# Row-tiled float32r GLA decay projection with replicated rank-16 columns, and fp32 row sums for the head norms

A Trainium2 kernel in Tile, reviewed for correctness before it was run.

## The reference

~~~python
import math
import jax
import jax.numpy as jnp
from jax import lax
import numpy as np
D_MODEL = 1024
BATCH = 1
SEQ = 512
DEPTH = 2
CHUNK = 64
EPS = 1e-6
GLA_HEADS = 4
GLA_DK = D_MODEL // 8
GLA_DV = D_MODEL // 4
GLA_RANK = 16
GLA_TAU = 16.0
MLSTM_HEADS = 4
MLSTM_DK = D_MODEL // 8
MLSTM_DV = D_MODEL // 4
MLSTM_CONV = 4
SSD_HEAD_DIM = 64
SSD_INNER = D_MODEL
SSD_HEADS = SSD_INNER // SSD_HEAD_DIM
SSD_GROUPS = 2
SSD_STATE = 128
SSD_CONV = 4
D_FF = 2816
FFN_CONV = 3
N_BRANCH = 3
GLA_QK = GLA_HEADS * GLA_DK
GLA_V = GLA_HEADS * GLA_DV
MLSTM_QK = MLSTM_HEADS * MLSTM_DK
MLSTM_V = MLSTM_HEADS * MLSTM_DV
SSD_BC = SSD_GROUPS * SSD_STATE
SSD_CONV_DIM = SSD_INNER + 2 * SSD_BC
IN_SIZES = (GLA_QK, GLA_QK, GLA_V, GLA_RANK, GLA_V, 2 * MLSTM_QK, MLSTM_V, MLSTM_HEADS, MLSTM_HEADS, MLSTM_V, SSD_INNER, SSD_CONV_DIM, SSD_HEADS, N_BRANCH * D_MODEL)
D_IN = sum(IN_SIZES)
SPLIT_POINTS = tuple(int(s) for s in np.cumsum(IN_SIZES)[:-1])
kernel_name = 'hybrid_gla_mlstm_ssd_convffn'
def rmsnorm(x, g):
    xf = x.astype(jnp.float32)
    y = xf * lax.rsqrt(jnp.mean(xf * xf, axis=-1, keepdims=True) + EPS)
    return (y * g).astype(x.dtype)
def group_rmsnorm(x, g, n_groups):
    bsz, t, w = x.shape
    xf = x.astype(jnp.float32).reshape(bsz, t, n_groups, w // n_groups)
    y = xf * lax.rsqrt(jnp.mean(xf * xf, axis=-1, keepdims=True) + EPS)
    return (y.reshape(bsz, t, w) * g).astype(x.dtype)
def causal_dwconv(x, w, b):
    k = w.shape[0]
    y = lax.conv_general_dilated(x, w[:, None, :], window_strides=(1,), padding=[(k - 1, 0)],
                                 dimension_numbers=('NWC', 'WIO', 'NWC'), feature_group_count=x.shape[-1])
    return y + b
def heads(x, n):
    return x.reshape(x.shape[:-1] + (n, -1))
def to_chunks(x):
    bsz, t = x.shape[:2]
    x = x.reshape((bsz, t // CHUNK, CHUNK) + x.shape[2:])
    return jnp.moveaxis(x, 3, 1)
def from_chunks(y):
    y = jnp.moveaxis(y, 1, 3)
    return y.reshape((y.shape[0], y.shape[1] * y.shape[2]) + y.shape[3:])
def causal_mask():
    return jnp.tril(jnp.ones((CHUNK, CHUNK), dtype=bool))
def chunk_scan(d_state, decay):
    def step(s, inp):
        d_n, dec_n = inp
        return dec_n * s + d_n, s
    s0 = jnp.zeros_like(d_state[:, :, 0])
    _, s_prev = lax.scan(step, s0, (jnp.moveaxis(d_state, 2, 0), jnp.moveaxis(decay, 2, 0)))
    return jnp.moveaxis(s_prev, 0, 2)
def gla(q, k, v, log_a):
    out_dtype = q.dtype
    f32 = jnp.float32
    q = to_chunks(q.astype(f32)) * (GLA_DK ** -0.5)
    k = to_chunks(k.astype(f32))
    v = to_chunks(v.astype(f32))
    b = jnp.cumsum(to_chunks(log_a), axis=3)
    b_last = b[:, :, :, -1:, :]
    q_dec = q * jnp.exp(b)
    scores = jnp.einsum('bhncd,bhnsd->bhncs', q_dec, k * jnp.exp(-b))
    scores = jnp.where(causal_mask(), scores, 0.0)
    o = jnp.einsum('bhncs,bhnsv->bhncv', scores, v)
    d_state = jnp.einsum('bhncd,bhncv->bhndv', k * jnp.exp(b_last - b), v)
    s_prev = chunk_scan(d_state, jnp.exp(jnp.swapaxes(b_last, -1, -2)))
    o = o + jnp.einsum('bhncd,bhndv->bhncv', q_dec, s_prev)
    return from_chunks(o).astype(out_dtype)
def mlstm(q, k, v, i_pre, f_pre):
    out_dtype = q.dtype
    f32 = jnp.float32
    q = to_chunks(q.astype(f32))
    k = to_chunks(k.astype(f32)) * (MLSTM_DK ** -0.5)
    v = to_chunks(v.astype(f32))
    ig = to_chunks(i_pre)
    b = jnp.cumsum(to_chunks(jax.nn.log_sigmoid(f_pre)), axis=-1)
    b_last = b[..., -1]
    a = b_last[..., None] - b + ig
    m_loc = jnp.max(a, axis=-1)
    w = jnp.exp(a - m_loc[..., None])
    d_c = jnp.einsum('bhnc,bhncd,bhncv->bhndv', w, k, v)
    d_n = jnp.einsum('bhnc,bhncd->bhnd', w, k)
    def step(carry, inp):
        c, n, m = carry
        dc_i, dn_i, mloc_i, bl_i = inp
        m_new = jnp.maximum(bl_i + m, mloc_i)
        s_old = jnp.exp(bl_i + m - m_new)
        s_new = jnp.exp(mloc_i - m_new)
        c_new = s_old[..., None, None] * c + s_new[..., None, None] * dc_i
        n_new = s_old[..., None] * n + s_new[..., None] * dn_i
        return (c_new, n_new, m_new), (c, n, m)
    init = (jnp.zeros_like(d_c[:, :, 0]), jnp.zeros_like(d_n[:, :, 0]), jnp.zeros_like(m_loc[:, :, 0]))
    xs = (jnp.moveaxis(d_c, 2, 0), jnp.moveaxis(d_n, 2, 0), jnp.moveaxis(m_loc, 2, 0), jnp.moveaxis(b_last, 2, 0))
    _, (c_prev, n_prev, m_prev) = lax.scan(step, init, xs)
    c_prev = jnp.moveaxis(c_prev, 0, 2)
    n_prev = jnp.moveaxis(n_prev, 0, 2)
    m_prev = jnp.moveaxis(m_prev, 0, 2)
    log_d = jnp.where(causal_mask(), b[..., :, None] - b[..., None, :] + ig[..., None, :], -jnp.inf)
    m_inter = b + m_prev[..., None]
    m_t = jnp.maximum(m_inter, jnp.max(log_d, axis=-1))
    wts = jnp.einsum('bhncd,bhnsd->bhncs', q, k) * jnp.exp(log_d - m_t[..., None])
    s_inter = jnp.exp(m_inter - m_t)
    num = jnp.einsum('bhncs,bhnsv->bhncv', wts, v) + s_inter[..., None] * jnp.einsum('bhncd,bhndv->bhncv', q, c_prev)
    den = jnp.sum(wts, axis=-1) + s_inter * jnp.einsum('bhncd,bhnd->bhnc', q, n_prev)
    h = num / jnp.maximum(jnp.abs(den), jnp.exp(-m_t))[..., None]
    return from_chunks(h).astype(out_dtype)
def ssd(x, dt, a_neg, b_in, c_in):
    out_dtype = x.dtype
    f32 = jnp.float32
    bsz = x.shape[0]
    j = SSD_HEADS // SSD_GROUPS
    xc = to_chunks(x.astype(f32))
    nc = xc.shape[2]
    xc = xc.reshape(bsz, SSD_GROUPS, j, nc, CHUNK, SSD_HEAD_DIM)
    bc = to_chunks(b_in.astype(f32))
    cc = to_chunks(c_in.astype(f32))
    dtc = to_chunks(dt).reshape(bsz, SSD_GROUPS, j, nc, CHUNK)
    b = jnp.cumsum(dtc * a_neg.reshape(SSD_GROUPS, j)[None, :, :, None, None], axis=-1)
    b_last = b[..., -1]
    cb = jnp.einsum('bgncz,bgnsz->bgncs', cc, bc)
    decay = jnp.exp(jnp.where(causal_mask(), b[..., :, None] - b[..., None, :], -jnp.inf))
    mix = cb[:, :, None] * decay * dtc[..., None, :]
    y = jnp.einsum('bgjncs,bgjnsp->bgjncp', mix, xc)
    w = jnp.exp(b_last[..., None] - b) * dtc
    d_state = jnp.einsum('bgjnc,bgncz,bgjncp->bgjnzp', w, bc, xc)
    d_state = d_state.reshape(bsz, SSD_HEADS, nc, SSD_STATE, SSD_HEAD_DIM)
    s_prev = chunk_scan(d_state, jnp.exp(b_last).reshape(bsz, SSD_HEADS, nc, 1, 1))
    s_prev = s_prev.reshape(bsz, SSD_GROUPS, j, nc, SSD_STATE, SSD_HEAD_DIM)
    y = y + jnp.einsum('bgncz,bgjnzp->bgjncp', cc, s_prev) * jnp.exp(b)[..., None]
    y = y.reshape(bsz, SSD_HEADS, nc, CHUNK, SSD_HEAD_DIM)
    return from_chunks(y).astype(out_dtype)
def mixer_layer(u, w_in, gla_wa, gla_ba, gla_norm, mlstm_conv_w, mlstm_conv_b, mlstm_bi, mlstm_bf, mlstm_norm,
                ssd_conv_w, ssd_conv_b, ssd_dt_bias, ssd_a_log, ssd_d, ssd_norm, gate_b, w_branch, w_out):
    f32 = jnp.float32
    bsz, t, _ = u.shape
    proj = u @ w_in
    (gq, gk, gv, ga, gg, mqk, mv, mi, mf, mo, sz, sxbc, sdt, gates) = jnp.split(proj, SPLIT_POINTS, axis=-1)
    log_a = jax.nn.log_sigmoid((ga @ gla_wa + gla_ba).astype(f32)) / GLA_TAU
    o_gla = gla(heads(gq, GLA_HEADS), heads(gk, GLA_HEADS), heads(gv, GLA_HEADS), heads(log_a, GLA_HEADS))
    y_gla = group_rmsnorm(o_gla.reshape(bsz, t, GLA_V), gla_norm, GLA_HEADS) * jax.nn.silu(gg)
    mqk = jax.nn.silu(causal_dwconv(mqk, mlstm_conv_w, mlstm_conv_b))
    mq, mk = jnp.split(mqk, 2, axis=-1)
    o_m = mlstm(heads(mq, MLSTM_HEADS), heads(mk, MLSTM_HEADS), heads(mv, MLSTM_HEADS),
                (mi + mlstm_bi).astype(f32), (mf + mlstm_bf).astype(f32))
    y_m = group_rmsnorm(o_m.reshape(bsz, t, MLSTM_V), mlstm_norm, MLSTM_HEADS) * jax.nn.sigmoid(mo)
    xbc = jax.nn.silu(causal_dwconv(sxbc, ssd_conv_w, ssd_conv_b))
    sx, sb, sc = jnp.split(xbc, [SSD_INNER, SSD_INNER + SSD_BC], axis=-1)
    dt = jax.nn.softplus((sdt + ssd_dt_bias).astype(f32))
    a_neg = -jnp.exp(ssd_a_log.astype(f32))
    xh = heads(sx, SSD_HEADS)
    y = ssd(xh, dt, a_neg, heads(sb, SSD_GROUPS), heads(sc, SSD_GROUPS))
    y = (y + ssd_d[:, None] * xh).reshape(bsz, t, SSD_INNER) * jax.nn.silu(sz)
    y_s = group_rmsnorm(y, ssd_norm, SSD_GROUPS)
    ys = jnp.stack([y_gla, y_m, y_s], axis=2)
    z = jnp.einsum('btkw,kwd->btkd', ys, w_branch)
    g = jax.nn.sigmoid(gates + gate_b).reshape(bsz, t, N_BRANCH, D_MODEL)
    return jnp.sum(g * z, axis=2) @ w_out
def conv_ffn(u, w_up, conv_w, conv_b, w_down):
    a = causal_dwconv(u @ w_up, conv_w, conv_b)
    gate, val = jnp.split(a, 2, axis=-1)
    return (jax.nn.silu(gate) * val) @ w_down
def setup_inputs(seed: int = 0) -> dict:
    key = jax.random.key(seed)
    ks = jax.random.split(key, 32)
    f32 = jnp.float32
    L = DEPTH
    res_scale = (2.0 * L) ** -0.5
    def nrm(k, shape, scale):
        return jax.random.normal(k, shape, f32) * scale
    dt0 = jnp.exp(jax.random.uniform(ks[15], (L, SSD_HEADS), f32, math.log(1e-3), math.log(1e-1)))
    return {
        'x': nrm(ks[0], (BATCH, SEQ, D_MODEL), 1.0),
        'norm_mix': 1.0 + nrm(ks[1], (L, D_MODEL), 0.02),
        'w_in': nrm(ks[2], (L, D_MODEL, D_IN), D_MODEL ** -0.5),
        'gla_wa': nrm(ks[3], (L, GLA_RANK, GLA_QK), GLA_RANK ** -0.5),
        'gla_ba': nrm(ks[4], (L, GLA_QK), 0.1),
        'gla_norm': 1.0 + nrm(ks[5], (L, GLA_V), 0.02),
        'mlstm_conv_w': nrm(ks[6], (L, MLSTM_CONV, 2 * MLSTM_QK), MLSTM_CONV ** -0.5),
        'mlstm_conv_b': nrm(ks[7], (L, 2 * MLSTM_QK), 0.02),
        'mlstm_bi': nrm(ks[8], (L, MLSTM_HEADS), 0.1),
        'mlstm_bf': jnp.linspace(3.0, 6.0, MLSTM_HEADS, dtype=f32)[None, :] + nrm(ks[9], (L, MLSTM_HEADS), 0.1),
        'mlstm_norm': 1.0 + nrm(ks[10], (L, MLSTM_V), 0.02),
        'ssd_conv_w': nrm(ks[11], (L, SSD_CONV, SSD_CONV_DIM), SSD_CONV ** -0.5),
        'ssd_conv_b': nrm(ks[12], (L, SSD_CONV_DIM), 0.02),
        'ssd_dt_bias': dt0 + jnp.log(-jnp.expm1(-dt0)),
        'ssd_a_log': jnp.log(jax.random.uniform(ks[13], (L, SSD_HEADS), f32, 1.0, 16.0)),
        'ssd_d': 1.0 + nrm(ks[14], (L, SSD_HEADS), 0.1),
        'ssd_norm': 1.0 + nrm(ks[16], (L, SSD_INNER), 0.02),
        'gate_b': nrm(ks[17], (L, N_BRANCH * D_MODEL), 0.1),
        'w_branch': nrm(ks[18], (L, N_BRANCH, D_MODEL, D_MODEL), D_MODEL ** -0.5),
        'w_out': nrm(ks[19], (L, D_MODEL, D_MODEL), D_MODEL ** -0.5 * res_scale),
        'norm_ffn': 1.0 + nrm(ks[20], (L, D_MODEL), 0.02),
        'w_up': nrm(ks[21], (L, D_MODEL, 2 * D_FF), D_MODEL ** -0.5),
        'ffn_conv_w': nrm(ks[22], (L, FFN_CONV, 2 * D_FF), FFN_CONV ** -0.5),
        'ffn_conv_b': nrm(ks[23], (L, 2 * D_FF), 0.02),
        'w_down': nrm(ks[24], (L, D_FF, D_MODEL), D_FF ** -0.5 * res_scale),
        'norm_final': 1.0 + nrm(ks[25], (D_MODEL,), 0.02),
    }
def reference(x, norm_mix, w_in, gla_wa, gla_ba, gla_norm, mlstm_conv_w, mlstm_conv_b, mlstm_bi, mlstm_bf,
              mlstm_norm, ssd_conv_w, ssd_conv_b, ssd_dt_bias, ssd_a_log, ssd_d, ssd_norm, gate_b, w_branch,
              w_out, norm_ffn, w_up, ffn_conv_w, ffn_conv_b, w_down, norm_final):
    h = x
    for l in range(DEPTH):
        h = h + mixer_layer(rmsnorm(h, norm_mix[l]), w_in[l], gla_wa[l], gla_ba[l], gla_norm[l],
                            mlstm_conv_w[l], mlstm_conv_b[l], mlstm_bi[l], mlstm_bf[l], mlstm_norm[l],
                            ssd_conv_w[l], ssd_conv_b[l], ssd_dt_bias[l], ssd_a_log[l], ssd_d[l], ssd_norm[l],
                            gate_b[l], w_branch[l], w_out[l])
        h = h + conv_ffn(rmsnorm(h, norm_ffn[l]), w_up[l], ffn_conv_w[l], ffn_conv_b[l], w_down[l])
    return rmsnorm(h, norm_final)
_drawn_inputs = setup_inputs
def setup_inputs(seed=0):
    import zlib
    import numpy as np
    out = dict(_drawn_inputs(seed))
    spreads = {}
    factors = {'norm_mix': 3.229,
     'gla_ba': 5.625,
     'gla_norm': 8.0,
     'mlstm_conv_b': 62.3,
     'mlstm_bi': 64.0,
     'mlstm_norm': 42.337,
     'ssd_conv_b': 5.352,
     'ssd_norm': 25.889,
     'gate_b': 2.972,
     'norm_ffn': 4.976,
     'ffn_conv_b': 4.953,
     'norm_final': 7.856,
     'ssd_d': 8.0}
    for name, (base, spread) in spreads.items():
        noise = np.random.default_rng([zlib.crc32(name.encode()), seed]).standard_normal(out[name].shape)
        drawn = base * np.exp(spread * noise) if base else spread * noise
        out[name] = jnp.asarray(drawn.astype(out[name].dtype))
    for name, factor in factors.items():
        out[name] = (out[name] * factor).astype(out[name].dtype)
    return out
~~~

## The kernel before

This version passed the check below.

Parts that the change does not touch are left out, as marked.

~~~python
from contextlib import ExitStack
import numpy as np
import concourse.bass as bass
import concourse.tile as tile
from concourse import mybir
from concourse._compat import with_exitstack
F32 = mybir.dt.float32
F32R = mybir.dt.float32r
I32 = mybir.dt.int32
BF16 = mybir.dt.bfloat16
AF = mybir.ActivationFunctionType
ALU = mybir.AluOpType
PSUM = bass.MemoryType.PSUM
DRAM = bass.MemoryType.DRAM
P = 128
L = 2
D = 1024
T = 512
KT = D // P
NB = T // P
EPS = 1e-6
DFF = 2816
NFF = DFF // P
HALF = NFF // 2
BIG = -1.0e30
SIZES = dict(gq=512, gk=512, gv=1024, ga=16, gg=1024, mqk=1024, mv=1024, mi=4, mf=4, mo=1024, sz=1024, sxbc=1536,
             sdt=16, gates=3072)
OFF = {}
# ... lines 29 to 32 left out
PAR = {}
_o = 0
for _n, _s in dict(nm=8, ba=4, gn=8, mn=8, dd=8, gb=24, mcw=32, mcb=8, scw=48, scb=12, sn=8, nf=8, fcw=132, fcb=44,
                   rb=1, al=1, nz=8).items():
    PAR[_n] = _o
    _o += _s
NPAR = _o
HLO, HHI = PAR["gn"], PAR["gb"] + 24
CST = dict(ident=0, ones=128, neg=256, tri=384, scan=512, sgn=1024, mrow=1025, srow=1026)
NCST = 1027
MIX = ["S"]
# ... lines 44 to 46 left out
NSSD = len(MIX)
TOK = []
# ... lines 49 to 54 left out
SSD_AHEAD = 2
# ... lines 56 to 77 left out
NMIX = len(MIX)
N8 = NMIX + 2 * NFF
FFN_UP = (list(range(HALF + 2)), list(range(HALF + 2, NFF)))
# ... lines 81 to 103 left out
class Kern:
    def __init__(self, ctx, tc, xT, w8, w11, par, wa, cst, out):
# ... lines 106 to 109 left out
        pool = lambda name, bufs, **k: ctx.enter_context(tc.tile_pool(name=name, bufs=bufs, **k))
        self.pc = pool("pc", 1)
        self.ph = pool("ph", 1)
        self.pw = pool("pw", 2)
# ... lines 114 to 118 left out
        self.n = 0
        self.dq = nc.sync
        self.wide = False
        self.cst = self.pc.tile([P, NCST], F32, name="cst")
        self.cst_in, self.par_in = cst, par
        c = self.cst
        self.ident = c[:, 0:128]
        self.ones = c[:, 128:256]
        self.neg4 = c[:, 256:384].unsqueeze(1).to_broadcast([P, NB, P])
        self.scanmask = c[:, 512:1024]
        self.sgn = c[:, CST["sgn"]:CST["sgn"] + 1]
        self.mrow = c[:, CST["mrow"]:CST["mrow"] + 1]
        self.srow = c[:, CST["srow"]:CST["srow"] + 1]
        self.tri4f = c[:, 384:512].unsqueeze(1).to_broadcast([P, NB, P])
        self.tri4 = c[:, 384:512].bitcast(I32).unsqueeze(1).to_broadcast([P, NB, P])
        self.wa_in = wa
        self.pars = []
        for l in range(L):
            self.pars.append(self.pc.tile([P, NPAR], F32, name=f"par{l}"))
        self.par = self.pars[0]
        self.h = [None] * KT
        self.xT = xT
        self.kept = xT
        self.sct = [self.pc.tile([P, NB, P], F32, name=f"sct{i}") for i in range(2)]
        for s in self.sct:
            nc.gpsimd.memset(s, 0.0)
        self.nsct = 0
        self.onesb = self.pc.tile([P, 32], BF16, name="onesb")
        self.bg = Bg()
        self.chunks = []
        for l in range(L):
            i = 0
            while i < NMIX:
                if i in TOK:
                    self.chunks += [(2, l * N8 + i, k, 2) for k in range(2)]
                    i += 4
                    continue
                n = 1 if i == NSSD - 1 else 2
                self.chunks.append((0, l * N8 + i, KT, n))
                i += n
            for half in range(2):
                for i in FFN_UP[half]:
                    self.chunks.append((0, l * N8 + NMIX + 2 * i, KT, 2))
                for i in range(KT):
                    self.chunks.append((1, (l * 2 + half) * KT + i, HALF, 1))
        self.cc = 0
# ... lines 165 to 168 left out
    def t(self, name="t", shape=(P, T), dt=F32):
        self.n += 1
        return self.pt.tile(list(shape), dt, tag="t", name=f"{name}_{self.n}")
    def small(self, shape, name, bufs=2):
        self.n += 1
        return self.ps.tile(list(shape), F32, tag=name, name=f"{name}_{self.n}", bufs=bufs)
    def acc(self):
        self.n += 1
        if self.wide and self.n % 2:
            return self.mps()
        return self.pacc.tile([P, T], F32, tag="acc", name=f"acc_{self.n}")
    def mps(self):
        self.n += 1
        return self.pm.tile([P, T], F32, tag="m", name=f"m_{self.n}")
    def col(self, name, i=0):
        o = PAR[name] + i
        return self.par[:, o:o + 1]
    def act(self, out, in_, func=AF.Copy, bias=0.0, scale=1.0):
        return self.nc.scalar.activation(out, in_, func, bias=bias, scale=scale)
    def tt(self, out, a, b, op):
        return self.nc.vector.tensor_tensor(out, a, b, op=op)
    def mul(self, out, a, b):
        return self.tt(out, a, b, ALU.mult)
    def stt(self, out, a, s, b, op0, op1):
        return self.nc.vector.scalar_tensor_tensor(out, a, s, b, op0=op0, op1=op1)
    def mm(self, out, lhsT, rhs, start=True, stop=True):
        return self.nc.tensor.matmul(out, lhsT, rhs, start=start, stop=stop)
    def transpose(self, out, x):
        return self.nc.tensor.transpose(out, x, self.ident)
    def pair(self, name):
        return (self.t(name + "h", dt=F32R), self.t(name + "l", dt=F32R))
    def split_tile(self, y, name="y"):
        hi, lo = self.pair(name)
        self.act(hi, y)
        self.tt(lo, y, hi.bitcast(F32), ALU.subtract)
        return hi, lo
    def load(self):
        c, j = self.load_at
        if c >= len(self.chunks):
            return
        src, idx, nk, n = self.chunks[c]
        self.n += 1
        if src == 2:
            raw = self.pw.tile([P, 2, KT // 2 * P], F32, tag="raw", name=f"raw_{self.n}", bufs=RAW_BUFS)
            half = slice(nk * (KT // 2) * P, (nk + 1) * (KT // 2) * P)
            self.nc.sync.dma_start(raw, self.w8[idx + 2 * j:idx + 2 * j + 2, :, half].rearrange("j p c -> p j c"))
        else:
            raw = self.pw.tile([P, nk * P], F32, tag="raw", name=f"raw_{self.n}", bufs=RAW_BUFS)
            w = self.w8 if src == 0 else self.w11
            self.nc.sync.dma_start(raw, w[idx + j])
        self.raw_q.append(raw)
        self.load_at = [c, j + 1] if j + 1 < n else [c + 1, 0]
    def start(self):
        nc = self.nc
        nc.sync.dma_start(self.pars[0], self.par_in[0])
        half = KT // 2
        raws = []
        for j in range(2):
            self.n += 1
            raws.append(self.pw.tile([P, KT * P], F32, tag="raw", name=f"raw_{self.n}", bufs=RAW_BUFS))
        self.n += 1
        wh, wl = (self.pw.tile([P, KT, 2 * P], F32R, tag=t, name=f"{t}_{self.n}", bufs=W_BUFS) for t in ("wh", "wl"))
        self.split[0] = (wh, wl)
        for i in range(KT):
            self.h[i] = self.t("h")
        for k in range(2):
            ks = slice(k * half, (k + 1) * half)
            cs = slice(k * half * P, (k + 1) * half * P)
            nc.sync.dma_start(self.h[k * half], self.xT[:, k * half, :])
            for j in range(2):
                nc.sync.dma_start(raws[j][:, cs], self.w8[j][:, cs])
            for i in range(k * half + 1, (k + 1) * half):
                nc.sync.dma_start(self.h[i], self.xT[:, i, :])
        nc.sync.dma_start(self.cst, self.cst_in)
        for k in range(2):
            ks = slice(k * half, (k + 1) * half)
            cs = slice(k * half * P, (k + 1) * half * P)
            for j in range(2):
                r = raws[j][:, cs].rearrange("p (k c) -> p k c", c=P)
                o = slice(j * P, (j + 1) * P)
                self.act(wh[:, ks, o], r)
                self.tt(wl[:, ks, o], r, wh[:, ks, o].bitcast(F32), ALU.subtract)
            for i in range(k * half, (k + 1) * half):
                self.norm_tile(i)
                self.h[i] = None
        self.load_at, self.prep_at = [1, 0], [1, 0]
        self.load()
        nc.sync.dma_start(self.pars[1], self.par_in[1])
        for _ in range(RAW_BUFS - 1):
            self.load()
    def prep(self):
        with self.tc.high_priority(PREP_PRIO):
            self.prep_()
    def prep_(self):
        c, j = self.prep_at
        if c >= len(self.chunks):
            return
        if not self.raw_q:
            self.load()
        src, idx, nk, n = self.chunks[c]
        if src == 2:
            nk, n = KT // 2, 4
        raw = self.raw_q.pop(0)
        if j == 0:
            self.n += 1
            self.split[c] = (
                self.pw.tile([P, nk, n * P], F32R, tag="wh", name=f"wh_{self.n}", bufs=W_BUFS),
                self.pw.tile([P, nk, n * P], F32R, tag="wl", name=f"wl_{self.n}", bufs=W_BUFS))
        wh, wl = self.split[c]
        if src == 2:
            n = 2
            cs = slice(2 * j * P, 2 * (j + 1) * P)
            wh, wl = (w[:, :, cs].rearrange("p k (j c) -> p j k c", j=2) for w in (wh, wl))
            r = raw.rearrange("p j (k c) -> p j k c", c=P)
        else:
            wh, wl = wh[:, :, j * P:(j + 1) * P], wl[:, :, j * P:(j + 1) * P]
            r = raw.rearrange("p (k c) -> p k c", c=P)
        self.act(wh, r)
        self.tt(wl, r, wh.bitcast(F32), ALU.subtract)
        self.load()
        self.prep_at = [c, j + 1] if j + 1 < n else [c + 1, 0]
    def take(self):
        while self.prep_at[0] <= self.cc:
            self.prep()
        w = self.split.pop(self.cc)
        self.cc += 1
        return w
    def ahead(self):
        if self.prep_at[0] <= self.cc:
            self.prep()
    def after_unit(self):
        self.ahead()
        self.bg.tick()
    def first(self, out, ps):
        with self.tc.high_priority(EV_PRIO):
            self.mul(out, ps, self.rstd)
    def prods(self, ps, w, xs, cols, ks, first, last):
        wh, wl = w
        for k in ks:
            xh, xl = xs[k]
            for a, b in ((wh, xh), (wh, xl), (wl, xh)):
                self.mm(ps, a[:, k, cols], b, start=(k == first and a is wh and b is xh),
                        stop=(k == last and a is wl))
    def units(self, xs, evacs, boundary=False, mid=None):
        nk = len(xs)
        ws = [self.take()]
        n = ws[0][0].shape[2] // P
        if boundary and n == 1 and len(evacs) > 1:
            ws.append(self.take())
        cols = [(ws[0], slice(i * P, (i + 1) * P)) for i in range(n)]
        if len(ws) > 1:
            cols.append((ws[1], slice(0, P)))
        if boundary and len(cols) == 2:
            pss = [self.acc(), self.acc()]
            half = nk - 1 if mid else nk // 2
            plan = [(0, range(nk - 1)), (1, range(half)), (0, [nk - 1]), (1, range(half, nk))]
            for i, ks in plan:
                if mid is not None and i == 0 and len(ks) == 1:
                    with self.tc.high_priority(MID_PRIO):
                        mid[0]()
                self.prods(pss[i], cols[i][0], xs, cols[i][1], ks, 0, nk - 1)
                if mid is None and i == 0 and len(ks) == 1:
                    evacs[0](pss[0])
                    self.after_unit()
            if mid is not None:
                with self.tc.high_priority(MID_PRIO):
                    mid[1]()
# ... lines 336 to 338 left out
            self.after_unit()
        else:
            for (w, cs), ev in zip(cols, evacs):
                ps = self.acc()
# ... lines 343 to 345 left out
    def units_tok(self, xs, evac):
        pss = []
        for kh in range(2):
            wh, wl = self.take()
            for b in range(NB):
                if kh == 0:
# ... lines 352 to 366 left out
    def norm_tile(self, i, keep=None):
        hi, lo = (self.ph.tile([P, T], F32R, name=f"u{c}{i}_{self.n}", tag=f"u{c}{i}") for c in "hl")
        self.n += 1
        g = self.gcol[:, i:i + 1]
        self.act(hi, self.h[i], AF.Copy, scale=g)
        self.stt(lo, self.h[i], g, hi.bitcast(F32), ALU.mult, ALU.subtract)
        self.u.append((hi, lo))
        self.square_tile(i)
        if keep is not None:
            self.nc.sync.dma_start(keep[:, i, :], self.h[i])
    def square_tile(self, i):
        q = self.t("sq")
        self.act(q, self.h[i], AF.Square)
        if self.sq is not None:
            self.tt(q, q, self.sq, ALU.add)
        self.sq = q
    def norm_end(self):
        ps = self.mps()
        self.colsum(ps, 0, self.sq)
        x, rc, s = (self.small([P, NB], n) for n in ("nx", "rcol", "nt"))
        self.nc.vector.tensor_scalar(x, ps[:, 0:NB], 1.0 / D, EPS, op0=ALU.mult, op1=ALU.add)
        self.rsqrt(rc, x, s)
        self.rcol = rc
# ... lines 390 to 393 left out
    def rsqrt(self, y, x, s=None):
        self.nc.vector.tensor_scalar(y.bitcast(I32), x.bitcast(I32), -0.5, float(0x5F3759DF), op0=ALU.mult, op1=ALU.add)
        if s is None:
            s = self.t("nt")[:x.shape[0]]
        for _ in range(3):
            self.mul(s, x, y)
            self.stt(s, s, -0.5, y, ALU.mult, ALU.mult)
            self.stt(y, s, 1.5, y, ALU.add, ALU.mult)
    def conv(self, ps, taps, wname, wi, nt, bname, bi):
        x = self.t("cx")
        self.first(x, ps)
        c = self.t("cc")
        self.act(c, x, AF.Identity, bias=self.col(bname, bi), scale=self.col(wname, (taps - 1) * nt + wi))
        for j in range(1, taps):
            self.stt(c[:, j:], x[:, :T - j], self.col(wname, (taps - 1 - j) * nt + wi), c[:, j:], ALU.mult, ALU.add)
        return c, x
    def silu2(self, c, th=None):
        th = self.t("th") if th is None else th
        self.act(th, c, AF.Tanh, scale=0.5)
        self.stt(c, th, 1.0, c, ALU.add, ALU.mult)
        return c
    def bcast(self, row, parts=P, out=None, cols=slice(0, T)):
        o = self.t("bc") if out is None else out
        self.dq.dma_start(o, row.partition_broadcast(parts))
        return o
    def rows(self, ps):
        nc = self.nc
        blk = lambda b: slice(b * P, (b + 1) * P)
        sm = self.t("sm")
        self.first(sm, ps)
        self.sm = sm
        rbs = self.small([P, 2], "rbs")
        self.mul(rbs[:, 0:1], self.col("rb"), self.sgn)
        mcol = self.small([P, 1], "mcol")
        zs = self.t("zs")
        self.act(zs, sm, AF.Identity, bias=rbs[:, 0:1], scale=self.sgn)
        la = self.ph.tile([P, 5, T], F32, tag="la", name=f"la_{self.n}")
        self.n += 1
        ag, ab = [la[:, h] for h in range(4)], la[:, 4]
        self.act(ab, zs, AF.Abs)
        zg = []
        yield
        for h in range(4):
            p2 = self.mps()
            self.mm(p2, self.wa[:, h * P:(h + 1) * P], sm)
            z = self.t("zg")
            self.act(z, p2, AF.Identity, bias=self.col("ba", h))
            self.act(ag[h], p2, AF.Abs, bias=self.col("ba", h))
            zg.append(z)
            if h == 1:
                yield
        yield
        self.act(la, la, AF.Exp, scale=-1.0)
        ex = self.small([P, 1], "ex")
        self.act(ex, self.col("al"), AF.Exp)
        self.mul(mcol, ex, self.mrow)
        u = self.t("u1")
        nc.vector.tensor_scalar(u, ab, 1.0, None, op0=ALU.add)
        d1 = self.t("d1")
        self.stt(d1, u, -1.0, ab, ALU.add, ALU.subtract)
        self.act(la, la, AF.Ln, bias=1.0)
        for _ in range(RY1):
            yield
        self.tt(u, ab, d1, ALU.subtract)
        sp = d1
        self.stt(sp, zs, 0.0, u, ALU.max, ALU.add)
        lf = u
        self.act(lf, sp, AF.Copy, scale=mcol[:, 0:1])
        bt = self.t("bt")
        nc.vector.tensor_tensor_scan(bt, self.scanmask, lf, 0.0, op0=ALU.mult, op1=ALU.add)
        q = slice(96, 128)
        ig = self.t("ig")
        self.act(ig[q], zs[64:96], AF.Copy)
        m = self.t("mm")
        nc.vector.tensor_tensor_scan(m[q], lf[q], ig[q], 0.0, op0=ALU.add, op1=ALU.max)
        ra, rb = self.t("ra"), self.t("rb")
        self.act(ra, bt, AF.Copy, scale=-1.0)
        self.tt(ra[q], ig[q], bt[q], ALU.subtract)
        r1 = self.t("r1")
        self.tt(r1[q], bt[q], m[q], ALU.subtract)
        for _ in range(RY2):
            yield
        eb = self.t("eb")
        s = slice(32, 64)
        self.act(eb[s], bt[s], AF.Exp)
        si = ig
        self.act(si[q, blk(0)], r1[q, blk(0)], AF.Exp)
        for b in range(1, NB):
            self.act(si[q, blk(b)], r1[q, blk(b)], AF.Exp, bias=m[q, b * P - 1:b * P])
        em = lf
        self.act(em[q], m[q], AF.Exp, scale=-1.0)
        self.act(rb, sp, AF.Copy, scale=self.srow)
        for b in range(NB):
            self.act(rb[q, blk(b)], ra[q, blk(b)], AF.Exp, bias=r1[q, b * P + P - 1:b * P + P])
        wd = ab
        for b in range(NB):
            self.act(wd[s, blk(b)], bt[s, blk(b)], AF.Exp, scale=-1.0, bias=bt[s, b * P + P - 1:b * P + P])
        self.mul(wd[s], wd[s], rb[s])
        self.act(rb[64:96], wd[s], AF.Copy)
        el = self.small([P, NB], "el")
        self.act(el[s], eb[s, P - 1::P], AF.Copy)
        dr = self.pd.tile([64, T], F32, name=f"dr_{self.n}", tag="dr")
        de = self.pd.tile([16, NB], F32, name=f"de_{self.n}", tag="de")
        self.n += 1
        g = self.dq
        g.dma_start(dr[16:32], bt[32:48])
        g.dma_start(dr[32:48], eb[32:48])
# ... lines 501 to 504 left out
        self.dr = dr
        self.elb = self.small([P, 16, NB], "elb", 1)
        g.dma_start(self.elb, de.partition_broadcast(P))
        yield
# ... lines 509 to 523 left out
    def gla_head(self, h, rsum):
# ... lines 525 to 531 left out
        nc.vector.tensor_scalar(nb[:, 1], B[:, 63::P], 1.0 / 16, None, op0=ALU.mult)
        nc.vector.tensor_scalar(nb[:, 2], B[:, P - 1::P], 1.0 / 16, None, op0=ALU.mult)
        eq, ek, es, e2 = (self.t("ge") for _ in range(4))
        for b in range(NB):
            self.act(eq[:, blk(b)], B[:, blk(b)], AF.Exp, scale=1.0 / 16, bias=nb[:, 0, b:b + 1])
            self.act(ek[:, blk(b)], B[:, blk(b)], AF.Exp, scale=-1.0 / 16, bias=nb[:, 1, b:b + 1])
        yield
        for b in range(NB - 1):
            self.act(es[:, blk(b)], B[:, blk(b)], AF.Exp, scale=-1.0 / 16, bias=nb[:, 2, b:b + 1])
        self.act(e2[:, P:], B[:, P:], AF.Exp, scale=1.0 / 16)
        dec = self.small([P, NB], "gdec")
        self.act(dec[:, 1:], e2[:, 2 * P - 1::P], AF.Copy)
        self.gb[h] = None
        self.mul(eq, eq, qs)
        self.mul(ek, ek, ks)
        self.tt(es[:, :3 * P], es[:, :3 * P], ks[:, :3 * P], ALU.mult)
        self.tt(e2[:, P:], e2[:, P:], qs[:, P:], ALU.mult)
        yield
        p1, p2 = self.mps(), self.mps()
        for b in range(NB):
            self.mm(p1[:, blk(b)], ek[:, blk(b)], eq[:, blk(b)])
        for b in range(NB - 1):
            self.transpose(p2[:, blk(b)], es[:, blk(b)])
        sct = self.sct[self.nsct % 2]
        self.nsct += 1
        nc.vector.copy_predicated(sct, self.tri4, p1.rearrange("p (b c) -> p b c", b=NB))
        kt = self.t("kt")
        self.act(kt[:, :3 * P], p2[:, :3 * P])
        yield
        p1, p2 = self.mps(), self.mps()
        self.mm(p1[:, 0:256], kt[:, blk(0)], v.blk(0, slice(0, 256)))
        self.mm(p1[:, 256:512], kt[:, blk(1)], v.blk(1, slice(0, 256)))
        self.mm(p2[:, 0:256], kt[:, blk(2)], v.blk(2, slice(0, 256)))
        S = [None] + [self.small([P, 258], "st", 6) for _ in range(3)]
        self.act(S[1][:, :256], p1[:, 0:256])
        self.stt(S[2][:, :256], S[1][:, :256], dec[:, 1:2], p1[:, 256:512], ALU.mult, ALU.add)
        self.stt(S[3][:, :256], S[2][:, :256], dec[:, 2:3], p2[:, 0:256], ALU.mult, ALU.add)
        yield
        og = yield from self.mix_out(h, v, sct, S, e2, "gn", rsum)
        self.og[h] = og
    def mix_out(self, h, v, sc, S, qd, gname, rsum):
        blk = lambda b: slice(b * P, (b + 1) * P)
        og, sqs = [], []
        for j in range(2):
            po = self.mps()
            vc = slice(j * P, (j + 1) * P)
            for b in range(NB):
                self.mm(po[:, blk(b)], v.blk(b, vc), sc[:, b, :], stop=(b == 0))
                if b:
                    self.mm(po[:, blk(b)], S[b][:, vc], qd[:, blk(b)], start=False)
            o, q = self.t("og"), self.t("sqo")
            self.act(q, po, AF.Square)
            self.act(o, po, AF.Copy, scale=self.halfp(gname, 2 * h + j))
            og.append(o)
            sqs.append(q)
            if j == 0:
                yield
        self.tt(sqs[0], sqs[0], sqs[1], ALU.add)
        for _ in range(MOY):
            yield
        pr = self.mps()
        self.sums(pr, sqs[0])
        self.act(rsum[:, blk(h)], pr[:, 0:P])
        return og
    def sums(self, ps, x, last=True):
        s12 = self.t("s12", (P, 2, T), BF16)
        parts = [s12[:, 0], s12[:, 1], self.t("s3", dt=BF16)]
        self.act(parts[0], x)
        self.tt(x, x, parts[0], ALU.subtract)
        self.act(parts[1], x)
        self.tt(parts[2], x, parts[1], ALU.subtract)
        for i, part in enumerate(parts):
            for b in range(NB):
                self.mm(ps[32 * b:32 * b + 32, 0:P], self.onesb, part[:, b * P:(b + 1) * P], start=(i == 0),
                        stop=(i == 2))
    def halfp(self, name, i):
        o = PAR[name] - HLO + i
        return self.hpar[:, o:o + 1]
    def mlstm_head(self, h, rsum, rden):
        nc = self.nc
        blk = lambda b: slice(b * P, (b + 1) * P)
        q2, k2, v = self.mq[h], self.mk[h], self.mv[h]
        R1, SI = self.bcast(self.dr[h:h + 1]), self.bcast(self.dr[4 + h:5 + h])
        yield
        const = 0.25 * 128.0 ** -0.5
        self.tt(R1.rearrange("p (b c) -> p b c", b=NB), R1.rearrange("p (b c) -> p b c", b=NB), self.neg4, ALU.add)
        yield
        p1, p2 = self.mps(), self.mps()
        for b in range(NB):
            self.mm(p1[:, blk(b)], k2[:, blk(b)], q2[:, blk(b)])
        for b in range(NB - 1):
            self.transpose(p2[:, blk(b)], k2[:, blk(b)])
        kt = self.t("kt")
        for b in range(NB - 1):
            self.act(kt[:, blk(b)], p2[:, blk(b)], AF.Copy, scale=self.cb[:, b, 96 + h:97 + h])
        for b in range(NB):
            self.act(R1[:, blk(b)], R1[:, blk(b)], AF.Exp, bias=self.ca[:, b, 96 + h:97 + h])
        wt = R1
        self.stt(wt, p1, const, R1, ALU.mult, ALU.mult)
        dec = self.small([P, NB], "gdec")
        self.act(dec[:, 1:], SI[:, 2 * P - 1::P], AF.Copy)
        self.stt(SI[:, P:], q2[:, P:], const, SI[:, P:], ALU.mult, ALU.mult)
        yield
        S = [None] + [self.small([P, 258], "st", 6) for _ in range(3)]
        for b in range(NB - 1):
            p1 = self.mps()
            self.mm(p1[:, :258], kt[:, blk(b)], v.blk(b, slice(0, 258)))
            if b == 0:
                self.act(S[1], p1[:, :258])
            else:
                self.stt(S[b + 1], S[b], dec[:, b:b + 1], p1[:, :258], ALU.mult, ALU.add)
        yield
        pr = self.mps()
        for b in range(NB):
            self.mm(pr[32 * b:32 * b + 32, 0:P], self.ones[:, :32], wt[:, blk(b)], stop=(b == 0))
        for b in range(1, NB):
            self.mm(pr[32 * b:32 * b + 32, 0:P], S[b][:, 256:257].to_broadcast([P, 32]), SI[:, blk(b)], start=False)
        self.act(rden[:, blk(h)], pr[:, 0:P], AF.Abs)
        og = yield from self.mix_out(h, v, wt.rearrange("p (b c) -> p b c", b=NB), S, SI, "mn", rsum)
        self.og2[h] = og
    def norm_rows(self, rsum, nh, width, eps, den=None, rden=None):
        r = slice(0, 32 * nh)
        x = self.t("rx")
        if den is None:
            self.nc.vector.tensor_scalar(x[r], rsum[r], 1.0 / width, eps, op0=ALU.mult, op1=ALU.add)
        else:
            d = self.t("rd")
            self.tt(d, rden, den, ALU.max)
            self.nc.vector.tensor_scalar(d, d, 1.0e18, None, op0=ALU.min)
            self.stt(d, d, eps, d, ALU.mult, ALU.mult)
            self.stt(x, rsum, 1.0 / width, d, ALU.mult, ALU.add)
        yield
        y = self.t("ry")
        self.rsqrt(y[r], x[r])
        dn = self.pd.tile([4, T], F32, name=f"dn_{self.n}", tag="dn")
        self.n += 1
        for b in range(NB):
            bs = slice(b * P, (b + 1) * P)
            self.dq.dma_start(dn[:, bs].unsqueeze(0), y[32 * b:32 * b + 1].rearrange("p (h t) -> p h t", h=nh))
        yield
        self.rr = []
        for i in range(nh):
            self.rr.append(self.bcast(dn[i:i + 1]))
    def colsum(self, ps, o, q):
        for b in range(NB):
            self.mm(ps[:, o + b:o + b + 1], q[:, b * P:(b + 1) * P], self.ones[:, 0:1])
    def rows_of_cols(self, y):
        ps = self.mps()
        for b in range(NB):
            self.transpose(ps[:, b * P:(b + 1) * P], y[:, b:b + 1].to_broadcast([P, P]))
        return ps
    def ssd_group(self, g):
        nc = self.nc
        blk = lambda b: slice(b * P, (b + 1) * P)
        while not self.rows_ready or self.sc[g] is None:
            yield
        B2, C2 = self.sb[g], self.sc[g]
        ca, cb, dr = self.ca, self.cb, self.dr
        p1, p2 = self.mps(), self.mps()
        for b in range(NB):
            self.mm(p1[:, blk(b)], B2[:, blk(b)], C2[:, blk(b)])
        for b in range(NB - 1):
            self.transpose(p2[:, blk(b)], B2[:, blk(b)])
        cbt = self.t("cbt")
        bt = self.t("btk")
        self.mul(cbt.rearrange("p (b c) -> p b c", b=NB), p1.rearrange("p (b c) -> p b c", b=NB), self.tri4f)
        self.act(bt[:, :3 * P], p2[:, :3 * P])
        self.sb[g] = None
        yield
        xw = [self.t("xw") for _ in range(NB - 1)]
        xd = []
        for i in range(4):
            while self.sx[4 * g + i] is None:
                yield
            x2 = self.sx[4 * g + i]
            p1 = self.mps()
            for b in range(NB):
                self.transpose(p1[:, blk(b)], x2[:, blk(b)])
            xt = self.t("xd")
            j = 8 * g + 2 * i
            for b in range(NB):
                src = p1[:, blk(b)].rearrange("p (h c) -> p h c", h=2)
                w = cb[:, b, 32 + j:34 + j].unsqueeze(2).to_broadcast([P, 2, 64])
                self.mul(xt[:, blk(b)].rearrange("p (h c) -> p h c", h=2), src, w)
                if b < NB - 1:
                    w = cb[:, b, 64 + j:66 + j].unsqueeze(2).to_broadcast([P, 2, 64])
                    self.mul(xw[b][:, i * P:(i + 1) * P].rearrange("p (h c) -> p h c", h=2), src, w)
            xd.append(xt)
            yield
        S = [None]
        for b in range(NB - 1):
            p1 = self.mps()
            self.mm(p1, bt[:, blk(b)], xw[b])
            s = self.t("ss")
            if b == 0:
                self.act(s, p1)
            else:
                w = self.elb[:, 8 * g:8 * g + 8, b:b + 1].to_broadcast([P, 8, 64])
                self.mul(s.rearrange("p (h c) -> p h c", h=8), S[b].rearrange("p (h c) -> p h c", h=8), w)
                self.tt(s, s, p1, ALU.add)
            S.append(s)
        yield
        r4 = lambda a: a.rearrange("p (b c) -> p b c", b=NB)
        def mixes(i):
            r = []
            for jj in range(2):
                hd = 8 * g + 2 * i + jj
                e = self.bcast(dr[16 + hd:17 + hd])
                for b in range(NB):
                    nc.vector.tensor_scalar(e[:, blk(b)], e[:, blk(b)], ca[:, b, 32 + hd:33 + hd], 0.0, op0=ALU.add,
                                            op1=ALU.min)
                self.act(e, e, AF.Exp)
# ... lines 744 to 746 left out
            e2 = self.t("eb2")
            self.dq.dma_start(e2[0:64], dr[32 + hd:33 + hd].partition_broadcast(64))
            self.dq.dma_start(e2[64:128], dr[33 + hd:34 + hd].partition_broadcast(64))
            return r + [e2]
        q = []
        for i in range(4 + SSD_LEAD):
# ... lines 753 to 758 left out
            m0, m1, e2 = q.pop(0)
            p1, p2 = self.mps(), self.mps()
            for b in range(NB):
                for jj, m in enumerate((m0, m1)):
                    self.mm(p1[64 * jj:64 * jj + 64, blk(b)], xd[i][:, b * P + 64 * jj:b * P + 64 * jj + 64],
                            m[:, blk(b)])
            for b in range(1, NB):
                self.mm(p2[:, blk(b)], S[b][:, i * P:(i + 1) * P], C2[:, blk(b)])
            y = self.t("y")
            self.stt(y, self.sx[4 * g + i], self.halfp("dd", 4 * g + i), p1, ALU.mult, ALU.add)
            self.tt(e2[:, P:], e2[:, P:], p2[:, P:], ALU.mult)
            self.tt(y[:, P:], y[:, P:], e2[:, P:], ALU.add)
            self.sx[4 * g + i] = None
            self.sy[4 * g + i] = y
            yield
    def layer(self, l):
        nc = self.nc
        bg = self.bg
        self.par = self.pars[l]
        self.wa = self.pc.tile([P, T], F32, name=f"wa{l}", tag="wa", bufs=1)
        self.dq.dma_start(self.wa, self.wa_in[l])
        self.hpar = self.pc.tile([P, HHI - HLO], F32, name=f"hpar{l}", tag="hpar", bufs=2)
        nc.vector.tensor_scalar(self.hpar, self.par[:, HLO:HHI], 0.5, None, op0=ALU.mult)
        if l == 0:
            self.act(self.onesb, self.ones[:, :32])
        self.rows_ready = False
        self.gb = [None] * 4
        self.gq, self.gk, self.gv = [None] * 4, [None] * 4, [None] * 4
        self.mq, self.mk, self.mv = [None] * 4, [None] * 4, [None] * 4
        self.og, self.og2 = [None] * 4, [None] * 4
        self.sb, self.sc, self.sx, self.sy = [None] * 2, [None] * 2, [None] * 8, [None] * 8
        self.zacc = [None] * 8
        full = lambda xs: all(x is not None for x in xs)
        u = self.u
        def evx(i, store, j):
            def ev(ps):
                store[j] = self.silu2(*self.conv(ps, 4, "scw", i, 12, "scb", i))
            return ev
        evs = [lambda ps: bg.add(self.rows(ps))]
        for g in range(2):
            evs += [evx(8 + g, self.sb, g), evx(10 + g, self.sc, g)]
            evs += [evx(4 * g + i, self.sx, 4 * g + i) for i in range(4)]
        bg.add(self.ssd_group(0))
        bg.add(self.ssd_group(1))
# ... lines 803 to 822 left out
        def fin_s(g):
            while g not in ready:
                yield
            for _ in range(SQY):
                yield
            ps = self.mps()
            self.colsum(ps, 0, sqs[g])
            var, r = self.small([P, NB], "svar"), self.small([P, NB], "sr")
            nc.vector.tensor_scalar(var, ps[:, 0:NB], 1.0 / 512, 4 * EPS, op0=ALU.mult, op1=ALU.add)
            with self.tc.high_priority(EV_PRIO):
                self.rsqrt(r, var, self.small([P, NB], "srt"))
            yield
            rr = self.rows_of_cols(r)
            for j in range(4 * g, 4 * g + 4):
                y = self.sy[j]
                self.stt(y, y, self.col("sn", j), rr, ALU.mult, ALU.mult)
                ys.append(self.split_tile(y))
                self.sy[j] = None
                if j % 2:
# ... lines 842 to 953 left out
    def branch(self, u, k, done, stage, ahead=1):
        if stage == 2:
            self.merged = []
        G = {}
# ... lines 958 to 980 left out
    def ffn(self, l):
# ... lines 982 to 985 left out
        for half in range(2):
# ... lines 987 to 996 left out
            if half == 1:
                if last:
                    self.sq = None
                else:
                    self.norm_begin(self.pars[l + 1], "nm")
                    self.kept = self.pd.tile([P, KT, T], F32, name=f"kept{l}", tag="kept", bufs=1)
# ... lines 1003 to 1019 left out
    def finish(self, xs):
# ... lines 1021 to 1030 left out
        def acc():
            self.n += 1
            return self.pacc.tile([P, T], F32, tag="acc", name=f"acc_{self.n}")
# ... lines 1034 to 1104 left out
T_BUFS = 45
RAW_BUFS = 3
W_BUFS = 2
GLA_LAG = 2
MLS_LAG = 3
MOY = 2
SSD_LEAD = 1
WIDE = 2
MID_PRIO = 600
WARM = 3
SQY = 1
RY1 = 3
RY2 = 3
PREP_PRIO = 300
EV_PRIO = 300
FIN_PRIO = 300
@with_exitstack
def hybrid_trunk(ctx, tc, xT, w8, w11, par, wa, cst, out):
    k = Kern(ctx, tc, xT, w8, w11, par, wa, cst, out)
    k.run()
# ... lines 1125 to 1180 left out
def kernel(**inputs):
# ... lines 1182 to 1187 left out
    args = [nc.dram_tensor(f"in_{k}", v.shape, _mybir.dt.from_np(v.dtype), kind="ExternalInput").ap()
            for k, v in arrays.items()]
    out = nc.dram_tensor("out_0", (P, KT, T), F32, kind="ExternalOutput").ap()
# ... lines 1191 to 1196 left out
~~~

## The change

The rank-16 projection behind the GLA decay used four full-height fp32 matmuls, although only 16 of the 128 rows of `sm` carry it. The new version copies the 16 `ga` weight columns into unused columns of the other three quadrants, so each head finds its operand in its own 32-row group. It then runs the heads as four row tiles, with float32r hi/lo splits into four PSUM banks. The head-norm sums return to one fp32 matmul against `ones` per block, shared with the mLSTM denominator, which removes the bf16 tiles.

~~~diff
--- before.py
+++ after.py
@@ -6,9 +6,8 @@
 from concourse._compat import with_exitstack
 F32 = mybir.dt.float32
 F32R = mybir.dt.float32r
 I32 = mybir.dt.int32
-BF16 = mybir.dt.bfloat16
 AF = mybir.ActivationFunctionType
 ALU = mybir.AluOpType
 PSUM = bass.MemoryType.PSUM
 DRAM = bass.MemoryType.DRAM
@@ -142,9 +141,8 @@
         self.sct = [self.pc.tile([P, NB, P], F32, name=f"sct{i}") for i in range(2)]
         for s in self.sct:
             nc.gpsimd.memset(s, 0.0)
         self.nsct = 0
-        self.onesb = self.pc.tile([P, 32], BF16, name="onesb")
         self.bg = Bg()
         self.chunks = []
         for l in range(L):
             i = 0
@@ -217,8 +215,11 @@
             w = self.w8 if src == 0 else self.w11
             self.nc.sync.dma_start(raw, w[idx + j])
         self.raw_q.append(raw)
         self.load_at = [c, j + 1] if j + 1 < n else [c + 1, 0]
+    def spread(self, r):
+        o = r[:, :, 32:].rearrange("p k (g c) -> p k g c", c=32)[:, :, :, 16:]
+        self.nc.vector.tensor_copy(o, r[:, :, 0:16].unsqueeze(2).to_broadcast([P, r.shape[1], 3, 16]))
     def start(self):
         nc = self.nc
         nc.sync.dma_start(self.pars[0], self.par_in[0])
         half = KT // 2
@@ -244,8 +245,10 @@
             ks = slice(k * half, (k + 1) * half)
             cs = slice(k * half * P, (k + 1) * half * P)
             for j in range(2):
                 r = raws[j][:, cs].rearrange("p (k c) -> p k c", c=P)
+                if j == 0:
+                    self.spread(r)
                 o = slice(j * P, (j + 1) * P)
                 self.act(wh[:, ks, o], r)
                 self.tt(wl[:, ks, o], r, wh[:, ks, o].bitcast(F32), ALU.subtract)
             for i in range(k * half, (k + 1) * half):
@@ -282,8 +285,10 @@
             r = raw.rearrange("p j (k c) -> p j k c", c=P)
         else:
             wh, wl = wh[:, :, j * P:(j + 1) * P], wl[:, :, j * P:(j + 1) * P]
             r = raw.rearrange("p (k c) -> p k c", c=P)
+        if src == 0 and idx % N8 == 0 and j == 0:
+            self.spread(r)
         self.act(wh, r)
         self.tt(wl, r, wh.bitcast(F32), ALU.subtract)
         self.load()
         self.prep_at = [c, j + 1] if j + 1 < n else [c + 1, 0]
@@ -430,16 +435,21 @@
         la = self.ph.tile([P, 5, T], F32, tag="la", name=f"la_{self.n}")
         self.n += 1
         ag, ab = [la[:, h] for h in range(4)], la[:, 4]
         self.act(ab, zs, AF.Abs)
+        sh, sl = self.split_tile(sm, "sx")
         zg = []
         yield
+        ps = [self.mps() for _ in range(4)]
+        wh, wl = self.wa
+        for w, x in ((wh, sh), (wh, sl), (wl, sh)):
+            for h in range(4):
+                r = slice(32 * h, 32 * h + 32)
+                self.mm(ps[h], w[r], x[r], start=(w is wh and x is sh), stop=(w is wl))
         for h in range(4):
-            p2 = self.mps()
-            self.mm(p2, self.wa[:, h * P:(h + 1) * P], sm)
             z = self.t("zg")
-            self.act(z, p2, AF.Identity, bias=self.col("ba", h))
-            self.act(ag[h], p2, AF.Abs, bias=self.col("ba", h))
+            self.act(z, ps[h], AF.Identity, bias=self.col("ba", h))
+            self.act(ag[h], ps[h], AF.Abs, bias=self.col("ba", h))
             zg.append(z)
             if h == 1:
                 yield
         yield
@@ -593,18 +603,10 @@
         self.sums(pr, sqs[0])
         self.act(rsum[:, blk(h)], pr[:, 0:P])
         return og
     def sums(self, ps, x, last=True):
-        s12 = self.t("s12", (P, 2, T), BF16)
-        parts = [s12[:, 0], s12[:, 1], self.t("s3", dt=BF16)]
-        self.act(parts[0], x)
-        self.tt(x, x, parts[0], ALU.subtract)
-        self.act(parts[1], x)
-        self.tt(parts[2], x, parts[1], ALU.subtract)
-        for i, part in enumerate(parts):
-            for b in range(NB):
-                self.mm(ps[32 * b:32 * b + 32, 0:P], self.onesb, part[:, b * P:(b + 1) * P], start=(i == 0),
-                        stop=(i == 2))
+        for b in range(NB):
+            self.mm(ps[32 * b:32 * b + 32, 0:P], self.ones[:, :32], x[:, b * P:(b + 1) * P], stop=(last or b == 0))
     def halfp(self, name, i):
         o = PAR[name] - HLO + i
         return self.hpar[:, o:o + 1]
     def mlstm_head(self, h, rsum, rden):
@@ -641,10 +643,9 @@
             else:
                 self.stt(S[b + 1], S[b], dec[:, b:b + 1], p1[:, :258], ALU.mult, ALU.add)
         yield
         pr = self.mps()
-        for b in range(NB):
-            self.mm(pr[32 * b:32 * b + 32, 0:P], self.ones[:, :32], wt[:, blk(b)], stop=(b == 0))
+        self.sums(pr, wt, last=False)
         for b in range(1, NB):
             self.mm(pr[32 * b:32 * b + 32, 0:P], S[b][:, 256:257].to_broadcast([P, 32]), SI[:, blk(b)], start=False)
         self.act(rden[:, blk(h)], pr[:, 0:P], AF.Abs)
         og = yield from self.mix_out(h, v, wt.rearrange("p (b c) -> p b c", b=NB), S, SI, "mn", rsum)
@@ -774,14 +775,20 @@
     def layer(self, l):
         nc = self.nc
         bg = self.bg
         self.par = self.pars[l]
-        self.wa = self.pc.tile([P, T], F32, name=f"wa{l}", tag="wa", bufs=1)
-        self.dq.dma_start(self.wa, self.wa_in[l])
+        wa = self.small([P, P], "wa", 1)
+        for h in range(4):
+            hs = slice(h * P, (h + 1) * P)
+            r = 32 * h + (16 if h else 0)
+            self.dq.dma_start(wa[r:r + 16], self.wa_in[l][0:16, hs])
+            r = 32 * h + (0 if h else 16)
+            self.dq.dma_start(wa[r:r + 16], self.wa_in[l][16:32, hs])
+        self.wa = [self.ps.tile([P, P], F32R, tag=n, name=f"{n}{l}", bufs=1) for n in ("wah", "wal")]
+        self.act(self.wa[0], wa)
+        self.tt(self.wa[1], wa, self.wa[0].bitcast(F32), ALU.subtract)
         self.hpar = self.pc.tile([P, HHI - HLO], F32, name=f"hpar{l}", tag="hpar", bufs=2)
         nc.vector.tensor_scalar(self.hpar, self.par[:, HLO:HHI], 0.5, None, op0=ALU.mult)
-        if l == 0:
-            self.act(self.onesb, self.ones[:, :32])
         self.rows_ready = False
         self.gb = [None] * 4
         self.gq, self.gk, self.gv = [None] * 4, [None] * 4, [None] * 4
         self.mq, self.mk, self.mv = [None] * 4, [None] * 4, [None] * 4
~~~

## The check

The check is the build for the chip, then a run in the instruction-level simulator with its race detector on. The run must end, and the outputs must be finite and agree with the reference within bounds. The ways it can end:

A. it passes
B. a data race: two accesses to the same memory (SBUF, PSUM or DRAM) that nothing orders, a PSUM bank conflict among them
C. a semaphore race: a wait that different increments can meet, or an increment or clear that is not ordered with a wait and can change what the wait sees
D. deadlock or hang: instructions wait on each other for ever, whether the build finds the cycle, the simulator stops, or the run times out
E. NaN or inf turns up in an output or on the way
F. wrong values: finite, but they differ from the reference by more than the check allows
G. a read of memory that was never written or still holds another tile's data, or an access out of bounds
H. the build refuses the kernel: no space, an operand or instruction that the hardware rules do not allow, or a check of the builder such as low-precision accumulation
I. the chip stops the program with an error

## The review, before the run

**Column replication.** `spread` views `r[:, :, 32:]` as three groups of 32 and writes their upper halves: columns 48–63, 80–95 and 112–127. The live columns are `ga` 0–15, dt 32–47 (`dr[16:32], bt[32:48]`), the input gate from 64 and the forget gate from 96, four heads each. There is no overlap. Source and destination share no element, and both shapes are [P, k, 3, 16], with k 4 in `start` and 8 in `prep_`. `src == 0 and idx % N8 == 0 and j == 0` holds only for layer 1's S tile; `start` treats layer 0's. FFN indices into `w8` begin at `NMIX`, so none matches. The copy precedes the `act` and `tt` that read `raw`, and Tile orders them.

**Former spare rows now carry data.** These rows pass through the exponentials and then the transposes.
- `eb` and `wd` take exponents at or below 0, because `lf` is non-positive or zero.
- `m` starts at 0 and follows max(lf+m, ig). So `bt - m + m_prev` and `ig - bt + bt_end - m_end` are at most 0.
- `em` is exp(-m), and m ≥ ig. `ga` has a spread of about 3.2, so the value stays finite.
- No DMA exports these rows. Safe.

**The `wa` tile.** Eight DMAs write rows 0–15 and 16–31 for h=0, then 48–63/32–47, 80–95/64–79 and 112–127/96–111. All 128 rows are written. The old full-height matmul against `sm` already required zeros outside the `ga` rows, so `wa_in[l][16:32]` supplies the zero halves. dt and gate rows are multiplied by zero. Layer 1's `bufs=1` tiles wait only for layer 0's finished reads.

**Row-tiled matmuls.** `w[r]` is [32,128] and `x[r]` is [32,512], starting at 0/32/64/96. The Trainium skill's TensorE page allows those starts. Each head owns a bank and keeps the same row group for all three terms. Two row tiles therefore never write one bank, which the PSUM page warns raises a collision. `start` is true only for (wh, sh) and `stop` only for `wl`, so each bank holds one group. M is 128, so no float32r column tiling arises. The dropped lo×lo term matches the scheme the main projections already use.

**PSUM slots.** This place deserves the least trust. `ps = [self.mps() for _ in range(4)]` needs four "m" banks before any evacuation, and the pool size is not shown. `units_tok` appears to keep one accumulator per token block across both `kh`. A four/four split of the eight banks fits that, and three "m" banks would deadlock at build. `ps[2]` and `ps[3]` stay live over the yield. The SSD generators are still spinning on `rows_ready`, and foreground units normally use `pacc`. Even a widened accumulator would find the slots of `ps[0]` and `ps[1]` free, so no later instruction should block these reads.

**SBUF.** Three 512-byte tiles replace the 2 KiB `wa` and `onesb`. `sh` and `sl` add two short-lived "t" tiles early in the layer, far from the 45-slot peak. The bf16 `s12`/`s3` tiles disappear.

**Sums.** Block b writes partitions 32b–32b+31, so its `start` clears only its own quadrant. With `last=False` only b=0 stops, and the `S[b]` terms continue groups 1–3, exactly as the old inline loop did. `wt` is not changed in place and remains valid for `mix_out`. fp32 against `ones` loses no accuracy relative to the bf16 parts.

**Ordering.** No manual semaphores are involved. Both evacuations of a bank are on ScalarE. `wah` and `wal` are written as float32r by ACT and DVE, as in `split_tile`. No use of `onesb` or `BF16` remains in the visible code.

Chances: A 77%, B 2%, C 1%, D 6%, E 2%, F 4%, G 1%, H 6%, I 1%.

Forecast: A.

## The result

The version passed the check. It also gave the right result on a Trainium2 chip.

## Why

**The replicated columns land only in free rows.** `spread` takes `r[:, :, 32:]`, cuts it into three groups of 32, and writes the upper 16 of each: columns 48–63, 80–95 and 112–127. The columns in use elsewhere are `ga` at 0–15, dt at 32–47, and the gates from 64 and 96. Had the slice kept the lower halves (`[:16]`), it would have overwritten dt and both gates.

**Each layer's S tile is spread once.** `start` handles chunk 0, and `prep_at` begins at `[1, 0]`, so `prep_` never sees that chunk. For layer 1 the guard is `src == 0 and idx % N8 == 0 and j == 0`. The `src == 0` term matters: the first `w11` tile also has index 0, and without that term its columns would be overwritten. Tile's tracking orders the copy between the load of `raw` and the `act` and `tt` that read it.

**The weights match the rows.** For h=0 the eight DMAs put `wa_in[l][0:16]` at rows 0–15. For the other heads `r = 32 * h + (16 if h else 0)` puts it at 48, 80 and 112, the rows that `spread` fills. `wa_in[l][16:32]` fills the other half of each quadrant, so all 128 rows are written before the split. For heads 1 to 3 that half meets dt or gate rows of `sm`, so it must be zero wherever the `sm` row is not. The code that fills `wa_in` is not printed. The pass shows only that any value there did no harm beyond the bounds.

**One bank per row tile.** `w[r]` and `x[r]` start at the same partition, and `ps[h]` belongs to one head. The Trainium skill's page on PSUM says two row tiles writing one bank and quadrant at once collide; four separate tiles avoid that. In each bank the first of the three terms has `start` and the last has `stop`. Setting `start` on every term would have dropped the earlier products.

**PSUM slots.** All four tiles are first written before the code reads any of them. Across the yield, `ps[2]` and `ps[3]` stay held; what other code requests from the "m" pool during it is not all printed. The readers of `ps[0]` and `ps[1]` come before the yield, so those two slots can be freed without any code that follows it. The build found no cycle. The size of the "m" pool is not shown, and the pass does not reveal it.

**Row sums.** `sums` writes quadrant b for block b, so each start clears only its own quadrant. With `last=False`, blocks 1 to 3 stay open for the `S[b]` terms, which use `start=False`. This is the same instruction sequence as the removed inline loop. The removed bf16 body subtracted in place from `x`; calling that body on `wt` would have destroyed the scores that `mix_out` reads next.

**Spare rows.** The copied `ga` values now pass through the exponentials in `rows`. The run stayed finite on the tested inputs. The constants `mrow`, `srow` and `sgn` that set the signs are not printed, so a bound for all inputs is not established.

**Numerics.** Of the four split products, the decay projection leaves out the low-by-low one, as `prods` already does. The sums are full fp32 against `ones`. No run with one of these changes left out is shown, so their separate effect on error is not run.

## On a chip

This version also gave the right result on a Trainium2 chip, so for that run nothing is left open about its values. In general a chip may overlap row tiles with a timing the simulator does not have, and the PSUM page says a shared bank and quadrant then raises an error or gives wrong sums; the code avoids this with one `ps[h]` per row group. Whether the row tiling made the kernel faster rests on nothing shown.

## The review in hindsight

The forecast was right. The deciding steps were the column count in `spread`, the row map of the eight `wa` DMAs, and "Each head owns a bank and keeps the same row group for all three terms". Together they covered the layout and collision risks.

Two steps were firmer than the code allows. "three "m" banks would deadlock at build" does not follow. Tile assigns a slot at first write and may run other ready work. The remaining two matmuls on `ps[0]` do not depend on `ps[3]`, so `ps[0]` could be finished, read and released while `ps[3]` waits.

The review also said the old full-height matmul "already required zeros outside the `ga` rows". For rows 16–31 it required only that `wa_in` times `sm` vanish. If the weight columns feeding `sm` rows 16–31 were zero, any finite `wa_in` values there were harmless before. The new layout pairs those rows with dt and gate rows, so real zeros are now needed wherever such a row is live. The old lines alone could not prove that; it called for the host code.

## What to carry to other kernels

When a small-K matmul is split into row tiles, check that the start partitions of both operands agree and that each row group has its own PSUM bank. List the live rows of every quadrant before copying data into spare ones, and follow the copies through later full-height steps. When padding rows of a weight move beside different data, ask again whether they are truly zero, since the old pairing may have hidden other values.
